# Transformer blocks with mixed attention, expert lookup and gated feed-forward layers

A Trainium2 kernel in raw Bass, and a series of changes to it. Each change is traced through the code, then its result is given.

The sync engine streams weight slots from HBM into a ring of six buffers, and the count `slot_begun` tells it when a buffer may be refilled. The tensor engine multiplies these slots with activations into PSUM banks, the scalar engine evicts many of the banks and applies activation functions, and the vector engine does norms, softmax arithmetic and residual sums. The expert phase and the feed-forward phase use three-term products: the scalar engine writes the high part of each weight half to `part_hi`, the vector engine writes the remainder to `part_lo`, and `passes` multiplies them with `u_hi`, `u_lo`, `w_hi` and `w_lo`. A half is 512 columns of a slot, and four halves are held at a time under the counts `hi_ready`, `lo_ready` and `half_begun`. Every order between engines comes from semaphore counts, most of them built from the indices of hardware loops.

## The inputs

The reference program's inputs, by name, type and shape:

~~~text
x: float32 [1, 256, 1024]
mem: float32 [1, 256, 1024]
g_mix: float32 [1, 1024]
w_in: float32 [1, 1024, 2560]
qg_dil: float32 [1, 64]
kg_dil: float32 [1, 64]
qg_moba: float32 [1, 64]
kg_moba: float32 [1, 64]
qg_mem: float32 [1, 64]
kg_mem: float32 [1, 64]
g_memtok: float32 [1, 1024]
w_mem_kv: float32 [1, 1024, 512]
og_dil: float32 [1, 384]
og_moba: float32 [1, 384]
og_mem: float32 [1, 256]
w_out: float32 [1, 1024, 1024]
g_ffn: float32 [1, 1024]
w_peer_q: float32 [1, 1024, 2048]
peer_subkeys_1: float32 [1, 8, 128, 128]
peer_subkeys_2: float32 [1, 8, 128, 128]
peer_u: float32 [1, 16384, 1024]
peer_v: float32 [1, 16384, 1024]
c_2: float32 [1, 1024]
positions_2: int32 [1, 256]
g_mix_2: float32 [2, 1024]
w_ada_2: float32 [2, 1024, 6144]
b_ada_2: float32 [2, 6144]
w_in_2: float32 [2, 1024, 6824]
b_fox_f_2: float32 [2, 8]
g_mla_q_2: float32 [2, 384]
w_mla_uq_2: float32 [2, 384, 768]
g_mla_kv_2: float32 [2, 256]
w_mla_ukv_2: float32 [2, 256, 1024]
w_o_fox_2: float32 [2, 512, 1024]
w_o_mla_2: float32 [2, 512, 1024]
w_o_sb_2: float32 [2, 512, 1024]
w_out_2: float32 [2, 1024, 1024]
g_ffn_2: float32 [2, 1024]
w_ffn_gate_2: float32 [2, 1024, 2816]
w_ffn_up_2: float32 [2, 1024, 2816]
w_ffn_down_2: float32 [2, 2816, 1024]
g_final_2: float32 [1024]
~~~

## The kernel

This version passes the check below. Parts that the changes do not touch are left out, as marked.

~~~python
import math
from contextlib import ExitStack
import numpy as np
import concourse.bass as bass
from concourse import mybir
F32 = mybir.dt.float32
F32R = mybir.dt.float32r
U32 = mybir.dt.uint32
I32 = mybir.dt.int32
ALU = mybir.AluOpType
ACT = mybir.ActivationFunctionType
AX_X = mybir.AxisListType.X
P = 128
D = 1024
DC = D // P
S = 256
HD = 64
EPS = 1e-6
NEG = -1e30
SCALE = 1.0 / math.sqrt(HD)
MLA_SCALE = 96 ** -0.5
NLAYER = 2
FT = 22
NKEY = 128
LOWEST = -3.0e38
RING = 6
W_IN_QK, W_IN_V, MEM_K, MEM_V, W_OUT1, PEER_Q = 14, 8, 2, 2, 8, 16
ADA = 48
PEER_SLOTS = 2 * NKEY
S_QK = 0
S_V = S_QK + W_IN_QK
S_MEM = S_V + W_IN_V
S_OUT1 = S_MEM + MEM_K + MEM_V
S_PQ = S_OUT1 + W_OUT1
S_PEER = S_PQ + PEER_Q
S_LAYER = S_PEER + PEER_SLOTS
PEER_HALVES, FFN_HALVES = 2 * PEER_SLOTS, 6 * FT
L_F, L_FQK, L_FV, L_KR, L_QL, L_KVL, L_SQK, L_SV, L_UQ, L_UK, L_UV, L_GATE, L_WO, L_OUT, L_FFN, L_SLOTS = (
    int(x) for x in np.cumsum([0, 1, 8, 4, 2, 3, 2, 8, 4, 4, 2, 2, 24, 12, 8, 3 * FT]))
NSLOT = S_LAYER + NLAYER * L_SLOTS
assert S_LAYER % RING == 0 and L_SLOTS % RING == 0
T_QK, T_V, T_MEM, T_PQ, T_KEYS, T_TURN, T_LAYER = (
    int(x) for x in np.cumsum([0, W_IN_QK, 4, 4, PEER_Q, 8, 3]))
LT_F, LT_FQK, LT_FV, LT_KR, LT_QL, LT_KVL, LT_SQK, LT_SV, LT_UQ, LT_UK, LT_UV, LT_GATE, L_TILES = (
    int(x) for x in np.cumsum([0, 1, 8, 2, 2, 3, 2, 8, 2, 8, 4, 2, 24]))
assert L_TILES % 2 == 0
N_X, N_MEM, N_GROUP, N_PEER, N_LAYER, L_NORMS = 0, 1, 2, 5, 6, 4
LN_MIX, LN_CQ, LN_CKV, LN_FFN = range(4)
HEADS1, HEADS2, SBH = 16, 16, 8
M_OUT1, L_MIX = 8, 32
C_ONES, C_BONES, C_IDENT, C_TRI, C_CAUS, C_CHNK, C_SB01, C_SBNEG, C_IOTA, C_IOTA16, C_INV, C_KEEP = (
    int(x) for x in np.cumsum([0, 128, 128, 128, 128, 384, 384, 384, 384, 128, 16, 2]))
E_DIST, E_LOGM, E_COLS = 0, 384, 768
# ... lines 54 to 93 left out
SLOPES = [2.0 ** (-8.0 * n / 12) for n in range(1, 13)]
DIL_SLOPES, MOBA_SLOPES = SLOPES[0::2], SLOPES[1::2]
V_GMIX, V_GMEM, V_GQK, V_OG, V_GFFN, V_C, V_GFIN, V_B2, V_LAYER = (
    int(x) for x in np.cumsum([0, 8, 8, 16, 8, 8, 8, 8, 2]))
VL_GMIX, VL_GFFN, VL_GQ, VL_GKV, VL_BADA, VL_BF, VL_COLS = (
    int(x) for x in np.cumsum([0, 8, 8, 3, 2, 48, 1]))
VN = V_B2 + 0
VN = V_LAYER + NLAYER * VL_COLS
def build(nc, stream, consts, early, vecs, x_in, mem_in, keys_in, pos_in, cond_in, sel_in, ada_in, out):
    with ExitStack() as ctx:
        def sb(name, shape, dt=F32):
            return ctx.enter_context(nc.sbuf_tensor(name, shape, dt))
        def sem(name):
            return ctx.enter_context(nc.semaphore(name))
# ... lines 108 to 133 left out
            def __init__(self):
                self.at = 0
# ... lines 136 to 178 left out
        G = arena[:, :].rearrange("p (i t) -> p i t", i=NKEY)
# ... lines 180 to 212 left out
        bank = [ctx.enter_context(nc.psum_tensor(f"bank{i}", [P, 512], F32)) for i in range(8)]
        ONES = cst[:, C_ONES:C_ONES + P]
        BONES = cst[:, C_BONES:C_BONES + P]
        IDENT = cst[:, C_IDENT:C_IDENT + P]
        TRI = cst[:, C_TRI:C_TRI + P]
# ... lines 218 to 292 left out
        def layer_col(n):
            return V_LAYER + n
        @block.sync
        def _(sp):
# ... lines 297 to 306 left out
            with sp.Fori(1, 1 + nfirst) as it:
                for s in range(RING):
                    sp.wait_ge(slot_begun, it * RING + (s + 2 - RING))
                    sp.dma_start(ring[:, s, :], stream[it * RING + s]).then_inc(loaded[s], 16)
            sp.wait_ge(mix_taken, M_OUT1)
            sp.dma_start(keysT, keys_in).then_inc(keys_loaded, 16)
            with sp.Fori(1 + nfirst, NSLOT // RING) as it:
                for s in range(RING):
                    sp.wait_ge(slot_begun, it * RING + (s + 2 - RING))
                    sp.dma_start(ring[:, s, :], stream[it * RING + s]).then_inc(loaded[s], 16)
            sp.wait_ge(fin_ready, 1)
            sp.dma_start(out, uT[:, :, :]).then_inc(stored, 16)
            sp.wait_ge(stored, 16)
        @block.tensor
        def _(pe):
            def slot(n, uses=0):
                pe.wait_ge(loaded[n % RING], (uses + (n // RING + 1)) * 16)
                return ring[:, n % RING, :]
            def free_bank(t, more=0):
                if not isinstance(more, int) or t >= 2:
                    pe.wait_ge(tile_out, more + (t - 1))
                return bank[t % 2]
            def linear(n, t, src, kc, uses=0, more=0, width=P):
                w = slot(n, uses)
                b = free_bank(t, more)
                for c in range(kc):
                    m = pe.matmul(b[0:width, 0:S], w[:, c * width:(c + 1) * width], src[:, c, :],
                                  start=c == 0, stop=c == kc - 1)
                    if c == 0:
                        m.then_inc(slot_begun, 1)
                m.then_inc(tile_full, 1)
                return m
            def tokens_major(n, t, src, kc, per, width, uses=0, more=0):
                for c in range(kc):
                    if c % per == 0:
                        w = slot(n + c // per, uses)
                    if c == 0:
                        pe.wait_ge(tile_out, more + t) if (t or not isinstance(more, int)) else None
                    for tt in range(2):
                        m = pe.matmul(bank[(t + tt) % 2][:, 0:width], src[:, c, tt * P:(tt + 1) * P],
                                      w[:, (c % per) * width:(c % per + 1) * width],
                                      start=c == 0, stop=c == kc - 1)
                        if c % per == 0 and tt == 0:
                            m.then_inc(slot_begun, 1)
                m.then_inc(tile_full, 2)
            def square_sum(k, chunks, more=0):
                pe.wait_ge(sq_ready, more + (k + 1))
                for c in range(chunks):
                    m = pe.matmul(bank[2][:, 0:S], ONES, sq[:, c, :], start=c == 0, stop=c == chunks - 1)
                m.then_inc(sum_ready, 1)
            def attention(heads, n0, pair0, kind, more=0, pmore=0):
                def c(m, v):
                    return m + v
                def scores(a):
                    pe.wait_ge(score_read, more + max(n0, n0 + a - 1)) if (a >= 2 or not isinstance(more, int)) else None
                    b = bank[2 + a % 2]
                    parts = kind(a)
                    for qt, lo, hi, col in ([(0, 0, 256, 0), (1, 0, 256, 256)] if heads[a][0]
                                            else [(0, 0, 128, 0), (1, 0, 256, 128)]):
                        for i, (lhs, rhs) in enumerate(parts):
                            m = pe.matmul(b[:, col:col + hi - lo], lhs(qt), rhs[:, lo:hi],
                                          start=i == 0, stop=i == len(parts) - 1)
                    m.then_inc(score_full, 1)
                def turn(a):
                    pe.wait_ge(prob_ready, more + n0 + a + 1)
                    if a >= 2 or not isinstance(more, int):
                        pe.wait_ge(pt_copied, more + max(n0, n0 + a - 1))
                    b, pr = bank[4 + a % 2], pr_sb[:, a % 3, :]
                    moves = ([(0, 0), (256, 128), (128, 256), (384, 384)] if heads[a][0]
                             else [(0, 0), (128, 128), (256, 256)])
                    for s, d in moves:
                        m = pe.transpose(b[:, d:d + P], pr[:, s:s + P], IDENT)
                    m.then_inc(pt_full, 1)
                def values(a):
                    full, v, h = heads[a]
                    pe.wait_ge(pt_copied, more + n0 + a + 1)
                    if a % 2 == 0 and (a >= 4 or not isinstance(pmore, int)):
                        pe.wait_ge(out_taken, pmore + max(pair0, pair0 + a // 2 - 1))
                    o = bank[6 + (a // 2) % 2][(a % 2) * HD:(a % 2 + 1) * HD, 0:S]
                    pt = pt_sb[:, a % 2, :]
                    pe.matmul(o, v[:, 0, h * HD:(h + 1) * HD], pt[:, 0:256], start=True, stop=False)
                    if full:
                        m = pe.matmul(o, v[:, 1, h * HD:(h + 1) * HD], pt[:, 256:512], start=False, stop=True)
                    else:
                        m = pe.matmul(o[:, P:S], v[:, 1, h * HD:(h + 1) * HD], pt[:, 256:384],
                                      start=False, stop=True)
                    m.then_inc(pv_full, 1)
                for a in range(len(heads) + 3):
                    if a < len(heads):
                        scores(a)
                    if 0 <= a - 2 < len(heads):
                        turn(a - 2)
                    if 0 <= a - 3:
                        values(a - 3)
# ... lines 401 to 426 left out
            pe.wait_ge(og_ready, 1)
            def mix(n, j, src, kc, c0=0, uses=0, more=0, base=0):
                w = slot(n, uses)
                if j >= 2 or not isinstance(more, int):
                    pe.wait_ge(mix_taken, more + (j - 1))
                for c in range(kc):
                    m = pe.matmul(bank[4 + j % 2][:, 0:S], w[:, (c0 + c) * P:(c0 + c + 1) * P], src[:, c, :],
                                  start=c == 0, stop=c == kc - 1)
                    if c == 0 and c0 == 0:
                        m.then_inc(slot_begun, 1)
                m.then_inc(mix_full, 1)
# ... lines 438 to 445 left out
            for j in range(8):
                tt, g0 = j // 4, (j % 4) * 4
                b = free_bank(T_KEYS + j)
                for g in range(4):
                    side, h = (g0 + g) // 8, (g0 + g) % 8
                    m = pe.matmul(b[:, g * P:(g + 1) * P], qry[:, 2 * h + side, tt * P:(tt + 1) * P],
                                  keysT[:, g0 + g, :], start=True, stop=True)
                m.then_inc(tile_full, 1)
            pe.wait_ge(picks_ready, 1)
            for k in range(3):
                b = free_bank(T_TURN + k)
                for tt in range(2):
                    m = pe.transpose(b[:, tt * P:(tt + 1) * P], picks[:, k, tt, :], IDENT)
                m.then_inc(tile_full, 1)
            pe.wait_ge(tile_out, T_LAYER)
            pe.drain().then_inc(pg_full, 2)
            with pe.Fori(0, S // 8) as it:
# ... lines 463 to 469 left out
            def zero_sums():
                pe.wait_ge(acc_zero, 1)
                for b in range(4):
                    pe.matmul(bank[4 + b][:, :], act2[:, 0, 0:P], cst[:, C_IDENT:C_IDENT + 512],
                              start=True, stop=False, skip_group_check=True)
            def passes(h, before, outs, u, l, **flags):
                pe.wait_ge(lo_ready, before + (h + 1))
                for c in range(4):
                    cc = (h % 2) * 4 + c
                    hi = part_hi[:, h % 4, c * P:(c + 1) * P]
                    lo = part_lo[:, h % 4, c * P:(c + 1) * P]
                    o, first, last = outs(cc)
                    m = pe.matmul(o, hi, u(cc), start=first, stop=False, **flags)
                    if c == 0 and h % 2 == 0:
                        m.then_inc(slot_begun, 1)
                    m = pe.matmul(o, hi, l(cc), start=False, stop=False, **flags)
                    if c == 0:
                        m.then_inc(half_begun, 1)
                    m = pe.matmul(o, lo, u(cc), start=False, stop=last, **flags)
                return m
            def expert_act(i, k, turns):
                more = turns * 6
                if not isinstance(more, int) or i >= 2:
                    pe.wait_ge(gelu_done, more + i)
                for h in (2 * k, 2 * k + 1):
                    m = passes(h, turns * 24, lambda c: (bank[i % 2][:, 0:S], c == 0, c == DC - 1),
                               lambda c: u_hi[:, c, :], lambda c: u_lo[:, c, :])
                m.then_inc(a_full, 1)
            def expert_sum(i, k, turns):
                pe.wait_ge(w_ready, turns * 6 + (i + 1))
                for h in (2 * k, 2 * k + 1):
                    m = passes(h, turns * 24, lambda c: (bank[4 + c // 2][:, (c % 2) * S:(c % 2 + 1) * S], False, False),
                               lambda c: w_hi[:, i % 2, :], lambda c: w_lo[:, i % 2, :], skip_group_check=True)
                m.then_inc(y_step, 1)
            zero_sums()
            pe.wait_ge(pg_out, S // 4 + 2)
            pe.wait_ge(usplit_ready, 1)
            expert_act(0, 0, 0)
            with pe.Fori(0, (NKEY - 2) // 6) as it:
                for r in range(1, 7):
                    expert_act(r, 2 * r - 1, it)
                    expert_sum(r - 1, 2 * r, it)
            i = NKEY - 1
            expert_act(i, 2 * i - 1, 0)
            expert_sum(i - 1, 2 * i, 0)
            expert_sum(i, 2 * i + 1, 0)
            with pe.Fori(0, NLAYER) as l:
                uses, tiles = l * (L_SLOTS // RING), l * L_TILES
                def lin(n, t, src, kc, width=P):
                    linear(S_LAYER + n, T_LAYER + t, src, kc, uses, tiles, width)
                square_sum(N_LAYER + LN_MIX, DC, l * L_NORMS)
                pe.wait_ge(u_ready, l * 2 + 4)
                lin(L_F, LT_F, uT, DC, 8)
                for j in range(8):
                    lin(L_FQK + j, LT_FQK + j, uT, DC)
                tokens_major(S_LAYER + L_FV, T_LAYER + LT_FV, uT, DC, 2, 512, uses, tiles)
                for n0, t0, k in ((L_KR, LT_KR, 2), (L_QL, LT_QL, 3), (L_KVL, LT_KVL, 2), (L_SQK, LT_SQK, 8)):
                    for j in range(k):
                        lin(n0 + j, t0 + j, uT, DC)
                tokens_major(S_LAYER + L_SV, T_LAYER + LT_SV, uT, DC, 2, 512, uses, tiles)
                square_sum(N_LAYER + LN_CQ, 3, l * L_NORMS)
                square_sum(N_LAYER + LN_CKV, 2, l * L_NORMS)
                pe.wait_ge(cq_ready, l + 1)
                for j in range(8):
                    w = slot(S_LAYER + L_UQ + j // 2, uses)
                    b = free_bank(T_LAYER + LT_UQ + j, tiles)
                    for c in range(3):
                        m = pe.matmul(b[:, 0:S], w[:, ((j % 2) * 3 + c) * P:((j % 2) * 3 + c + 1) * P], qlT[:, c, :],
                                      start=c == 0, stop=c == 2)
                        if c == 0 and j % 2 == 0:
                            m.then_inc(slot_begun, 1)
                    m.then_inc(tile_full, 1)
                for j in range(4):
                    w = slot(S_LAYER + L_UK + j // 2, uses)
                    b = free_bank(T_LAYER + LT_UK + j, tiles)
                    for c in range(2):
                        m = pe.matmul(b[:, 0:S], w[:, ((j % 2) * 2 + c) * P:((j % 2) * 2 + c + 1) * P], kvlT[:, c, :],
                                      start=c == 0, stop=c == 1)
                        if c == 0 and j % 2 == 0:
                            m.then_inc(slot_begun, 1)
                    m.then_inc(tile_full, 1)
                tokens_major(S_LAYER + L_UV, T_LAYER + LT_UV, kvlT, 2, 1, 512, uses, tiles)
                with pe.Fori(0, 24 // RING) as it:
                    for s in range(RING):
                        linear(S_LAYER + L_GATE + s, T_LAYER + LT_GATE + s, uT, DC, uses + it, tiles + it * RING)
                pe.wait_ge(cum_ready, l + 1)
                pe.wait_ge(sel_loaded, 16)
                pe.wait_ge(rot_ready, l + 1)
                def kind2(a):
                    h = a % 8
                    p0, r0 = (h % 2) * HD, (h % 4) * 32
                    if a < 8:
                        return [(lambda q: fqk[p0:p0 + HD, h // 2, q * P:(q + 1) * P], fqk[p0:p0 + HD, 4 + h // 2, :]),
                                (lambda q: sel[0:8, h * P:(h + 1) * P], ncum[0:8, 1, :])]
                    return [(lambda q: uq[p0:p0 + HD, h // 2, q * P:(q + 1) * P], ukT[p0:p0 + HD, h // 2, :]),
                            (lambda q: qrT[r0:r0 + 32, h // 4, q * P:(q + 1) * P], krT[r0:r0 + 32, 0, :])]
                attention([(False, f_v if a < 8 else m_v, a % 8) for a in range(16)], HEADS1, 8, kind2,
                          l * HEADS2, l * 12)
                def sb_z(b):
                    if b >= 2:
# ... lines 570 to 577 left out
                def sb_suffix(b):
# ... lines 579 to 582 left out
                    pe.matmul(o[:, 256:384], TRI, s_[:, 256:384], start=True, stop=True)
                    pe.matmul(o[:, 0:256], TRI, s_[:, 0:256], start=True, stop=False)
                    pe.matmul(o[:, P:S], ONES, s_[:, 256:384], start=False, stop=True).then_inc(c_full, 1)
                def sb_values(b):
                    pe.wait_ge(a_ready, l * SBH + b + 1)
# ... lines 588 to 590 left out
                    a_ = e_sb[:, b % 3, :]
                    pe.matmul(o, s_v[:, 0, b * HD:(b + 1) * HD], a_[:, 0:256], start=True, stop=False)
                    pe.matmul(o[:, P:S], s_v[:, 1, b * HD:(b + 1) * HD], a_[:, 256:384],
                              start=False, stop=True).then_inc(sbpv_full, 1)
                for b in range(SBH + 2):
                    if b < SBH:
                        sb_z(b)
                    if 0 <= b - 1 < SBH:
                        sb_suffix(b - 1)
                    if b >= 2:
                        sb_values(b - 2)
                for br in range(3):
                    if br == 0:
                        pe.wait_ge(out_taken, l * 12 + 8 + 12)
                    for j in range(8):
                        mix(S_LAYER + L_WO + br * 4 + j // 2, M_OUT1 + br * 8 + j, yT[:, br * 4:br * 4 + 4, :], 4,
                            (j % 2) * 4, uses, l * L_MIX)
                pe.wait_ge(merged_ready, l + 1)
                for j in range(8):
                    mix(S_LAYER + L_OUT + j, M_OUT1 + 24 + j, merged, DC, 0, uses, l * L_MIX)
                square_sum(N_LAYER + LN_FFN, DC, l * L_NORMS)
                pe.wait_ge(usplit_ready, l + 2)
                before = l * FFN_HALVES + PEER_HALVES
                def ffn_in(k, b, before):
                    for h in (2 * k, 2 * k + 1):
                        m = passes(h, before, lambda c: (bank[b][:, 0:S], c == 0, c == DC - 1),
                                   lambda c: u_hi[:, c, :], lambda c: u_lo[:, c, :])
                    return m
                def ffn_up(f, k, more, before):
                    if f >= 2:
                        pe.wait_ge(silu_done, more + (f - 1))
                    ffn_in(k, 2 * (f % 2), before).then_inc(g_full, 1)
                    if f >= 2:
                        pe.wait_ge(h_ready, more + (f - 1))
                    ffn_in(k + 1, 1 + 2 * (f % 2), before).then_inc(up_full, 1)
                def ffn_down(f, k, more, before):
                    pe.wait_ge(h_ready, more + (f + 1))
                    for h in (2 * k, 2 * k + 1):
                        m = passes(h, before,
                                   lambda c: (bank[4 + c // 2][:, (c % 2) * S:(c % 2 + 1) * S], False, False),
                                   lambda c: w_hi[:, f % 2, :], lambda c: w_lo[:, f % 2, :], skip_group_check=True)
                    m.then_inc(d_step, 1)
                ffn_up(0, 0, l * FT, before)
                pe.wait_ge(mix_taken, l * L_MIX + M_OUT1 + L_MIX)
                pe.wait_ge(acc_zero, l + 2)
                for b in range(4):
                    pe.matmul(bank[4 + b][:, :], wgt2[:, 1, 0:P], cst[:, C_IDENT:C_IDENT + 512],
                              start=True, stop=False, skip_group_check=True)
                ffn_up(1, 2, l * FT, before)
                ffn_down(0, 4, l * FT, before)
                with pe.Fori(0, (FT - 2) // 2) as it:
                    for r in (2, 3):
                        ffn_up(r, 3 * r - 1, l * FT + it * 2, before + it * 12)
                        ffn_down(r - 1, 3 * r + 1, l * FT + it * 2, before + it * 12)
                ffn_down(FT - 1, 3 * FT - 1, l * FT, before)
            square_sum(N_LAYER + NLAYER * L_NORMS, DC)
        @block.scalar
        def _(act):
            def evict(t, dst, more=0, func=ACT.Copy, scale=1.0, bias=0.0, width=S, rows=P, cols=None):
                act.wait_ge(tile_full, more + (t + 1))
                src = bank[t % 2][0:rows, 0:width]
                return act.activation(dst, src, func, scale=scale, bias=bias).then_inc(tile_out, 1)
            def take_root(k, width, more=0):
                act.wait_ge(sum_ready, more + (k + 1))
                act.activation(root[:, 0:S], bank[2][:, 0:S], ACT.Sqrt, scale=1.0 / width,
                               bias=small[:, 0:1]).then_inc(root_ready, 1)
            def attention(fulls, n0, more=0):
                def exps(a):
                    act.wait_ge(max_ready, more + n0 + a + 1)
                    if a >= 3 or not isinstance(more, int):
                        act.wait_ge(pt_full, more + max(n0, n0 + a - 2))
                    w = 256 if fulls[a] else 128
                    for qt in range(2):
                        lo, hi = (0, w) if qt == 0 else (w, w + 256)
                        m = act.activation(pr_sb[:, a % 3, lo:hi], sc_sb[:, a % 3, lo:hi], ACT.Exp,
                                           bias=small[:, 8 + 2 * (a % 3) + qt:9 + 2 * (a % 3) + qt],
                                           accum_out=small[:, 16 + 2 * (a % 3) + qt:17 + 2 * (a % 3) + qt])
                    m.then_inc(exp_done, 1)
                def copy(a):
                    act.wait_ge(pt_full, more + n0 + a + 1)
                    if a >= 2 or not isinstance(more, int):
                        act.wait_ge(pv_full, more + max(n0, n0 + a - 1))
                    w = 512 if fulls[a] else 384
                    act.activation(pt_sb[:, a % 2, 0:w], bank[4 + a % 2][:, 0:w], ACT.Copy).then_inc(pt_copied, 1)
                for a in range(len(fulls) + 2):
                    if a < len(fulls):
                        exps(a)
                    if a >= 2:
                        copy(a - 2)
# ... lines 680 to 720 left out
            def gelu(i, more):
# ... lines 722 to 724 left out
                act.activation(act2[:, i % 2, :], bank[i % 2][:, 0:S], ACT.Gelu).then_inc(gelu_done, 1)
            def split_slot(n, k, uses, before):
                act.wait_ge(loaded[n % RING], (uses + (n // RING + 1)) * 16)
                for h in (2 * k, 2 * k + 1):
                    if h >= 4 or not isinstance(before, int):
                        act.wait_ge(half_begun, before + (h - 2))
                    act.activation(part_hi[:, h % 4, :], ring[:, n % RING, (h % 2) * 512:(h % 2 + 1) * 512],
                                   ACT.Copy).then_inc(hi_ready, 1)
            def high_parts(k, turns):
                split_slot(S_PEER + k, k, turns * 2, turns * 24)
            act.drain().then_inc(gelu_done, 1)
# ... lines 736 to 759 left out
            with act.Fori(0, NLAYER) as l:
                tiles = l * L_TILES
                def ev(t, dst, **kw):
                    return evict(T_LAYER + t, dst, tiles, **kw)
                take_root(N_LAYER + LN_MIX, D, l * L_NORMS)
                ev(LT_F, fb[0:8, 0, :], rows=8, func=ACT.Identity, bias=small[0:8, 1:2])
                for j in range(8):
                    ev(LT_FQK + j, fqk[:, j, :], scale=SCALE if j < 4 else 1.0)
                for tt in range(2):
                    ev(LT_FV + tt, f_v[:, tt, :], width=512)
                for j in range(2):
                    ev(LT_KR + j, kr_raw[:, j, :])
                for j in range(3):
                    ev(LT_QL + j, qlT[:, j, :])
                for j in range(2):
                    ev(LT_KVL + j, kvlT[:, j, :])
                act.activation(fb[0:8, 1, :], fb[0:8, 0, :], ACT.Abs)
                act.drain()
                act.activation(fb[0:8, 2, :], fb[0:8, 1, :], ACT.Exp, scale=-1.0)
                act.drain()
                act.activation(fb[0:8, 3, :], fb[0:8, 2, :], ACT.Ln, bias=1.0).then_inc(f_ready, 1)
                for j in range(8):
                    ev(LT_SQK + j, sqk[:, j, :], scale=SCALE if j < 4 else 1.0)
                for tt in range(2):
                    ev(LT_SV + tt, s_v[:, tt, :], width=512)
                take_root(N_LAYER + LN_CQ, 384, l * L_NORMS)
                take_root(N_LAYER + LN_CKV, 256, l * L_NORMS)
                for j in range(8):
                    ev(LT_UQ + j, uq[:, j, :], scale=MLA_SCALE)
                for j in range(4):
                    ev(LT_UK + j, ukT[:, j, :])
                for tt in range(2):
                    ev(LT_UV + tt, m_v[:, tt, :], width=512)
                with act.Fori(0, 24 // RING) as it:
                    for s in range(RING):
                        evict(T_LAYER + LT_GATE + s, gates[:, bass.ds(it * RING + s, 1), :].rearrange("p a b -> p (a b)"),
                              tiles + it * RING, func=ACT.Sigmoid)
                attention([False] * 16, HEADS1, l * HEADS2)
                def sb_logs(b):
                    act.wait_ge(abs_ready, l * SBH + b + 1)
                    e = e_sb[:, b % 3, :]
                    act.activation(e, e, ACT.Exp, scale=-1.0)
                    act.drain()
                    act.activation(e, e, ACT.Ln, bias=1.0).then_inc(ln_ready, 1)
                def sb_exp(b):
                    act.wait_ge(ex_ready, l * SBH + b + 1)
                    act.activation(e_sb[:, b % 3, :], z_sb[:, b % 3, :], ACT.Exp).then_inc(a_ready, 1)
                for b in range(SBH + 1):
                    if b < SBH:
                        sb_logs(b)
                    if b >= 1:
                        sb_exp(b - 1)
                take_root(N_LAYER + LN_FFN, D, l * L_NORMS)
                def silu(f, more):
                    act.wait_ge(g_full, more + (f + 1))
                    if f >= 2:
                        act.wait_ge(h_ready, more + (f - 1))
                    act.activation(act2[:, f % 2, :], bank[2 * (f % 2)][:, 0:S], ACT.Silu).then_inc(silu_done, 1)
                uses, before = l * (L_SLOTS // RING), l * FFN_HALVES + PEER_HALVES
                def ffn_high(k, it=0):
                    split_slot(S_LAYER + L_FFN + k, k, uses + it, before + it * 12)
                for k in range(5):
                    ffn_high(k)
                    if k in (2, 4):
                        silu(k // 2 - 1, l * FT)
                with act.Fori(0, (FT - 2) // 2) as it:
                    for r in (2, 3):
                        for k in range(3 * r - 1, 3 * r + 2):
                            ffn_high(k, it)
                        silu(r, l * FT + it * 2)
                ffn_high(3 * FT - 1)
            take_root(N_LAYER + NLAYER * L_NORMS, D)
        @block.vector
        def _(v):
            def squares(src, chunks):
                v.tensor_tensor(sq[:, 0:chunks, :], src, src, ALU.mult).then_inc(sq_ready, 1)
# ... lines 836 to 849 left out
            def attention(heads, n0, pair0, mask, dst, more=0, pmore=0):
                def top(a):
                    v.wait_ge(score_full, more + n0 + a + 1)
                    if a >= 3 or not isinstance(more, int):
                        v.wait_ge(exp_done, more + max(n0, n0 + a - 2))
                    v.memset(small[:, 63:64], 0.0)
                    full = heads[a]
                    w = 256 if full else 128
                    mx = small[:, 24 + 2 * (a % 3):26 + 2 * (a % 3)]
                    b = bank[2 + a % 2]
                    if full:
                        v.tensor_copy(sc_sb[:, a % 3, :], b[:, :])
                        m = v.tensor_reduce(mx, b[:, :].rearrange("p (q k) -> p q k", q=2), AX_X, ALU.max)
                    else:
                        for qt in range(2):
                            lo, hi = (0, w) if qt == 0 else (w, w + 256)
                            m = v.tensor_tensor_reduce(sc_sb[:, a % 3, lo:hi], b[:, lo:hi], mask(a)[:, lo:hi],
                                                       1.0, LOWEST, ALU.add, ALU.max, mx[:, qt:qt + 1])
                    m.then_inc(score_read, 1)
                    v.drain()
                    v.tensor_scalar(small[:, 8 + 2 * (a % 3):10 + 2 * (a % 3)], mx, -1.0, None, ALU.mult)\
                        .then_inc(max_ready, 1)
                def normalise(a):
                    v.wait_ge(exp_done, more + n0 + a + 1)
                    r = small[:, 32 + 2 * (a % 3):34 + 2 * (a % 3)]
                    v.reciprocal(r, small[:, 16 + 2 * (a % 3):18 + 2 * (a % 3)])
                    v.drain()
                    w = 256 if heads[a] else 128
                    for qt in range(2):
                        lo, hi = (0, w) if qt == 0 else (w, w + 256)
                        pr = pr_sb[:, a % 3, lo:hi]
                        m = v.tensor_scalar(pr, pr, r[:, qt:qt + 1], None, ALU.mult)
                    m.then_inc(prob_ready, 1)
                def take(a):
                    v.wait_ge(pv_full, more + n0 + a + 1)
                    v.tensor_copy(dst(a // 2), bank[6 + (a // 2) % 2][:, 0:S]).then_inc(out_taken, 1)
                for a in range(len(heads) + 4):
                    if a < len(heads):
                        top(a)
                    if 0 <= a - 1 < len(heads):
                        normalise(a - 1)
                    if 0 <= a - 4 < len(heads) and (a - 4) % 2:
                        take(a - 4)
# ... lines 893 to 998 left out
            v.tensor_tensor(picks[:, 2, :, :].rearrange("p t (h k) -> p (t h) k", h=8), bests.rearrange("p a b c -> p (a b) c"),
                            gsum.rearrange("p a b -> p (a b)").unsqueeze(2).to_broadcast([P, 16, 16]),
                            ALU.mult).then_inc(picks_ready, 1)
            v.wait_ge(tile_out, T_LAYER)
            with v.Fori(0, S // 8) as it:
                for q in range(2):
# ... lines 1005 to 1019 left out
            v.drain()
            v.tensor_tensor(u_lo[:, :, :], uT[:, :, :], u_hi[:, :, :], ALU.subtract).then_inc(usplit_ready, 1)
            def rest_of_slot(n, k, before):
                for h in (2 * k, 2 * k + 1):
                    v.wait_ge(hi_ready, before + (h + 1))
                    v.tensor_tensor(part_lo[:, h % 4, :], ring[:, n % RING, (h % 2) * 512:(h % 2 + 1) * 512],
                                    part_hi[:, h % 4, :], ALU.subtract).then_inc(lo_ready, 1)
            def low_parts(k, turns):
                rest_of_slot(S_PEER + k, k, turns * 24)
            def weigh(i, more, gi):
# ... lines 1030 to 1075 left out
            MAGIC = 12582912.0
# ... lines 1077 to 1098 left out
            with v.Fori(0, NLAYER) as l:
                def lv(n, w=1):
                    return vec[:, bass.ds(l * VL_COLS + (V_LAYER + n), w)]
                def flat(a):
                    return a.rearrange("p a b -> p (a b)")
                def modc(n):
                    return flat(mod[:, bass.ds(l, 1), n:n + 1])
# ... lines 1106 to 1111 left out
                v.drain()
                norm(N_LAYER + LN_MIX, xT[:, :, :], lambda c: gm[:, c:c + 1], uT, DC, l * L_NORMS, u_ready,
                     lambda c: vec[:, c:c + 1])
                v.wait_ge(f_ready, l + 1)
                v.scalar_tensor_tensor(fb[0:8, 4, :], fb[0:8, 0, :], 0.0, fb[0:8, 3, :], ALU.min, ALU.subtract)
                v.drain()
                v.tensor_tensor_scan(ncum[0:8, 0, :], tab[0:8, 5, :],
# ... lines 1119 to 1121 left out
                v.wait_ge(rope_ready, 1)
                v.wait_ge(tile_out, l * L_TILES + T_LAYER + LT_KVL + 2)
                v.tensor_tensor(kr_raw[:, 0, :], kr_raw[:, 0, :], cosT[:, :], ALU.mult)
                v.tensor_tensor(kr_raw[:, 1, :], kr_raw[:, 1, :], sinT[:, :], ALU.mult)
                v.drain()
                v.tensor_tensor(krT[:, 0, :], kr_raw[:, 0, :], kr_raw[:, 1, :], ALU.add)
                norm(N_LAYER + LN_CQ, qlT, lambda c: small[:, 2 + c:3 + c], qlT, 3, l * L_NORMS)
                v.drain()
                norm(N_LAYER + LN_CKV, kvlT, lambda c: small[:, 5 + c:6 + c], kvlT, 2, l * L_NORMS, cq_ready)
                v.wait_ge(tile_out, l * L_TILES + T_LAYER + LT_UQ + 8)
                for k in range(2):
                    v.tensor_tensor(uq[:, 4 + k, :], uq[:, 4 + k, :], cosT[:, :], ALU.mult)
                    v.tensor_tensor(uq[:, 6 + k, :], uq[:, 6 + k, :], sinT[:, :], ALU.mult)
                v.drain()
                for k in range(2):
                    m = v.tensor_tensor(qrT[:, k, :], uq[:, 4 + k, :], uq[:, 6 + k, :], ALU.add)
                m.then_inc(rot_ready, 1)
                attention([False] * 16, HEADS1, 8,
                          lambda a: cst[:, C_CAUS:C_CAUS + 384] if a < 8 else cst[:, C_CHNK:C_CHNK + 384],
                          lambda p: yT[:, p, :], l * HEADS2, l * 12)
                def take_z(b):
                    v.wait_ge(z_full, l * SBH + b + 1)
                    if b >= 3:
                        v.wait_ge(sbpv_full, l * SBH + b - 2)
                    z = z_sb[:, b % 3, :]
                    v.tensor_copy(z, bank[2 + b % 2][:, 0:384]).then_inc(z_copied, 1)
                    v.drain()
                    v.scalar_tensor_tensor(e_sb[:, b % 3, :], z, -1.0, z, ALU.mult, ALU.max).then_inc(abs_ready, 1)
                def softplus(b):
                    v.wait_ge(ln_ready, l * SBH + b + 1)
                    z, s_ = z_sb[:, b % 3, :], sp_sb[:, b % 3, :]
                    if b >= 3:
                        v.wait_ge(c_full, l * SBH + b - 2)
# ... lines 1155 to 1159 left out
                def exponent(b):
                    v.wait_ge(c_full, l * SBH + b + 1)
                    z = z_sb[:, b % 3, :]
                    v.tensor_tensor(z, z, bank[4 + b % 2][:, 0:384], ALU.subtract).then_inc(ex_ready, 1)
                take_z(0)
                for b in range(SBH + 2):
# ... lines 1166 to 1175 left out
                for br in range(3):
                    for j in range(8):
                        jj = br * 8 + j
                        v.wait_ge(mix_full, l * L_MIX + M_OUT1 + jj + 1)
                        if jj == 0:
                            v.wait_ge(tile_out, l * L_TILES + T_LAYER + L_TILES)
                        dst = merged[:, j, :] if br == 0 else prod[:, 0, :]
                        v.tensor_tensor(dst, bank[4 + jj % 2][:, 0:S], gates[:, jj, :], ALU.mult).then_inc(mix_taken, 1)
                        if br:
                            v.drain()
# ... lines 1186 to 1190 left out
                v.drain()
                norm(N_LAYER + LN_FFN, xT[:, :, :], lambda c: gm[:, 8 + c:9 + c], uT, DC, l * L_NORMS, u_ready,
                     lambda c: vec[:, 24 + c:25 + c])
                v.memset(wgt2[:, 1, 0:P], 0.0)
                v.drain().then_inc(acc_zero, 1)
                v.tensor_copy(u_hi[:, :, :], uT[:, :, :])
                v.drain()
                v.tensor_tensor(u_lo[:, :, :], uT[:, :, :], u_hi[:, :, :], ALU.subtract).then_inc(usplit_ready, 1)
                def hidden(f, more):
                    v.wait_ge(up_full, more + (f + 1))
                    v.wait_ge(silu_done, more + (f + 1))
                    if f >= 2:
                        v.wait_ge(d_step, more + (f - 1))
                    v.tensor_tensor(wgt2[:, f % 2, :], bank[1 + 2 * (f % 2)][:, 0:S], act2[:, f % 2, :], ALU.mult)
                    v.drain()
                    v.tensor_copy(w_hi[:, f % 2, :], wgt2[:, f % 2, :])
                    v.drain()
                    v.tensor_tensor(w_lo[:, f % 2, :], wgt2[:, f % 2, :], w_hi[:, f % 2, :], ALU.subtract)\
                        .then_inc(h_ready, 1)
                def ffn_low(k, it=0):
                    rest_of_slot(S_LAYER + L_FFN + k, k, l * FFN_HALVES + PEER_HALVES + it * 12)
                for k in range(6):
                    ffn_low(k)
                    if k in (3, 5):
                        hidden(k // 2 - 1, l * FT)
                with v.Fori(0, (FT - 2) // 2) as it:
                    for r in (2, 3):
                        for k in range(3 * r, 3 * r + 3):
                            ffn_low(k, it)
                        hidden(r, l * FT + it * 2)
                v.wait_ge(d_step, l * FT + FT)
                for c in range(DC):
                    v.scalar_tensor_tensor(xT[:, c, :], bank[4 + c // 2][:, (c % 2) * S:(c % 2 + 1) * S],
                                           vec[:, 40 + c:41 + c], xT[:, c, :], ALU.mult, ALU.add)
                v.drain()
            norm(N_LAYER + NLAYER * L_NORMS, xT[:, :, :], lambda c: vec[:, V_GFIN + c:V_GFIN + c + 1], uT, DC, 0,
                 fin_ready)
def feature_tile(w):
    k, m = w.shape
    return w.reshape(k // P, P, m).transpose(1, 0, 2).reshape(P, -1)
def weight_stream(i):
    out = np.zeros((NSLOT, P, 1024), np.float32)
    at = [0]
    def put(block):
        out[at[0], :, :block.shape[1]] = block
        at[0] += 1
    def tiles(w, per=1):
        for j in range(0, w.shape[1], P * per):
            put(np.concatenate([feature_tile(w[:, j + t * P:j + (t + 1) * P]) for t in range(per)], axis=1))
    def chunks(w, per):
        for c in range(0, w.shape[0], P * per):
            put(feature_tile(w[c:c + P * per]))
# ... lines 1243 to 1262 left out
    for l in range(NLAYER):
# ... lines 1264 to 1268 left out
        tiles(np.tile(kr, (1, 4)))
        tiles(np.tile(np.concatenate([kr[:, 16:], kr[:, :16]], axis=1), (1, 4)))
# ... lines 1271 to 1295 left out
def columns(a):
    return a.reshape(-1, P).T
def vectors(i):
    out = np.zeros((P, VN), np.float32)
    def put(at, a):
        out[:a.shape[0], at:at + a.shape[1]] = a
# ... lines 1302 to 1304 left out
    for n, k in (("qg_dil", 3), ("kg_dil", 3), ("qg_moba", 3), ("kg_moba", 3), ("qg_mem", 2), ("kg_mem", 2)):
        put(at, np.tile(i[n][0], (k, 2)).T)
# ... lines 1307 to 1320 left out
def token_chunks(a):
    return np.ascontiguousarray(a.T.reshape(DC, P, S).transpose(1, 0, 2))
def kernel(**inputs):
# ... lines 1324 to 1342 left out
    args = [nc.dram_tensor(n, a.shape, mybir.dt.from_np(a.dtype), kind="ExternalInput").ap() for n, a in arrays.items()]
    out = nc.dram_tensor("out_dram", (P, DC, S), F32, kind="ExternalOutput").ap()
# ... lines 1345 to 1349 left out
~~~

## The check

Each version is built for the chip and then run in the instruction-level simulator with its race detector on. The run must end, and the outputs must be finite and agree with the reference within bounds. A version can fail by a data race (a PSUM bank conflict among them), a semaphore race, a deadlock, NaN or inf, wrong values, a read of memory that it has not written, or a refusal by the build. The simulator fills memory that was never written with NaN and refuses most reads of bytes that still belong to an earlier tile.

## Change 1, to the kernel above

~~~diff
--- before.py
+++ after.py
@@ -34,7 +34,8 @@
 S_PQ = S_OUT1 + W_OUT1
 S_PEER = S_PQ + PEER_Q
 S_LAYER = S_PEER + PEER_SLOTS
-PEER_HALVES, FFN_HALVES = 2 * PEER_SLOTS, 6 * FT
+PEER_HALVES, GATE_HALVES, FFN_HALVES = 2 * PEER_SLOTS, 2 * 24, 6 * FT
+L_HALVES = GATE_HALVES + FFN_HALVES
 L_F, L_FQK, L_FV, L_KR, L_QL, L_KVL, L_SQK, L_SV, L_UQ, L_UK, L_UV, L_GATE, L_WO, L_OUT, L_FFN, L_SLOTS = (
     int(x) for x in np.cumsum([0, 1, 8, 4, 2, 3, 2, 8, 4, 4, 2, 2, 24, 12, 8, 3 * FT]))
 NSLOT = S_LAYER + NLAYER * L_SLOTS
@@ -549,9 +550,15 @@
                             m.then_inc(slot_begun, 1)
                     m.then_inc(tile_full, 1)
                 tokens_major(S_LAYER + L_UV, T_LAYER + LT_UV, kvlT, 2, 1, 512, uses, tiles)
+                pe.wait_ge(usplit_ready, l * 2 + 2)
                 with pe.Fori(0, 24 // RING) as it:
                     for s in range(RING):
-                        linear(S_LAYER + L_GATE + s, T_LAYER + LT_GATE + s, uT, DC, uses + it, tiles + it * RING)
+                        b = free_bank(T_LAYER + LT_GATE + s, tiles + it * RING)
+                        for h in (2 * s, 2 * s + 1):
+                            m = passes(h, l * L_HALVES + it * 12 + PEER_HALVES,
+                                       lambda c: (b[:, 0:S], c == 0, c == DC - 1),
+                                       lambda c: u_hi[:, c, :], lambda c: u_lo[:, c, :])
+                        m.then_inc(tile_full, 1)
                 pe.wait_ge(cum_ready, l + 1)
                 pe.wait_ge(sel_loaded, 16)
                 pe.wait_ge(rot_ready, l + 1)
@@ -609,8 +616,8 @@
                 for j in range(8):
                     mix(S_LAYER + L_OUT + j, M_OUT1 + 24 + j, merged, DC, 0, uses, l * L_MIX)
                 square_sum(N_LAYER + LN_FFN, DC, l * L_NORMS)
-                pe.wait_ge(usplit_ready, l + 2)
-                before = l * FFN_HALVES + PEER_HALVES
+                pe.wait_ge(usplit_ready, l * 2 + 3)
+                before = l * L_HALVES + (PEER_HALVES + GATE_HALVES)
                 def ffn_in(k, b, before):
                     for h in (2 * k, 2 * k + 1):
                         m = passes(h, before, lambda c: (bank[b][:, 0:S], c == 0, c == DC - 1),
@@ -788,12 +795,22 @@
                     ev(LT_UQ + j, uq[:, j, :], scale=MLA_SCALE)
                 for j in range(4):
                     ev(LT_UK + j, ukT[:, j, :])
+                uses = l * (L_SLOTS // RING)
+                def gate_high(k, it=0):
+                    split_slot(S_LAYER + L_GATE + k, k, uses + it, l * L_HALVES + PEER_HALVES + it * 12)
+                gate_high(0)
                 for tt in range(2):
                     ev(LT_UV + tt, m_v[:, tt, :], width=512)
-                with act.Fori(0, 24 // RING) as it:
+                gate_high(1)
+                with act.Fori(0, 24 // RING - 1) as it:
                     for s in range(RING):
+                        gate_high(s + 2, it)
                         evict(T_LAYER + LT_GATE + s, gates[:, bass.ds(it * RING + s, 1), :].rearrange("p a b -> p (a b)"),
                               tiles + it * RING, func=ACT.Sigmoid)
+                for j in range(24 - RING, 24):
+                    if j + 2 < 24:
+                        gate_high(j + 2)
+                    ev(LT_GATE + j, gates[:, j, :], func=ACT.Sigmoid)
                 attention([False] * 16, HEADS1, l * HEADS2)
                 def sb_logs(b):
                     act.wait_ge(abs_ready, l * SBH + b + 1)
@@ -815,7 +832,7 @@
                     if f >= 2:
                         act.wait_ge(h_ready, more + (f - 1))
                     act.activation(act2[:, f % 2, :], bank[2 * (f % 2)][:, 0:S], ACT.Silu).then_inc(silu_done, 1)
-                uses, before = l * (L_SLOTS // RING), l * FFN_HALVES + PEER_HALVES
+                before = l * L_HALVES + (PEER_HALVES + GATE_HALVES)
                 def ffn_high(k, it=0):
                     split_slot(S_LAYER + L_FFN + k, k, uses + it, before + it * 12)
                 for k in range(5):
@@ -1136,6 +1153,12 @@
                 for k in range(2):
                     m = v.tensor_tensor(qrT[:, k, :], uq[:, 4 + k, :], uq[:, 6 + k, :], ALU.add)
                 m.then_inc(rot_ready, 1)
+                v.tensor_copy(u_hi[:, :, :], uT[:, :, :])
+                v.drain()
+                v.tensor_tensor(u_lo[:, :, :], uT[:, :, :], u_hi[:, :, :], ALU.subtract).then_inc(usplit_ready, 1)
+                with v.Fori(0, 24 // RING) as it:
+                    for s in range(RING):
+                        rest_of_slot(S_LAYER + L_GATE + s, s, l * L_HALVES + it * 12 + PEER_HALVES)
                 attention([False] * 16, HEADS1, 8,
                           lambda a: cst[:, C_CAUS:C_CAUS + 384] if a < 8 else cst[:, C_CHNK:C_CHNK + 384],
                           lambda p: yT[:, p, :], l * HEADS2, l * 12)
@@ -1208,7 +1231,7 @@
                     v.tensor_tensor(w_lo[:, f % 2, :], wgt2[:, f % 2, :], w_hi[:, f % 2, :], ALU.subtract)\
                         .then_inc(h_ready, 1)
                 def ffn_low(k, it=0):
-                    rest_of_slot(S_LAYER + L_FFN + k, k, l * FFN_HALVES + PEER_HALVES + it * 12)
+                    rest_of_slot(S_LAYER + L_FFN + k, k, l * L_HALVES + (PEER_HALVES + GATE_HALVES) + it * 12)
                 for k in range(6):
                     ffn_low(k)
                     if k in (3, 5):
~~~

The gate projections now run as three-term high/low products through `passes`, with weight halves split by `split_slot` and `rest_of_slot`, and semaphore counts shifted by `GATE_HALVES`. Two things are to be checked: whether the waits on `half_begun`, `lo_ready`, `tile_out` and `usplit_ready` can all be met in every engine's program order, and whether `u_hi`, `u_lo`, `part_hi` and `part_lo` are rewritten only after their last reads.

`usplit_ready` gets 1 before the layers and two in each, so `l * 2 + 2` and `l * 2 + 3` ask for 2 to 5. In layer 0 gate tile j has index 91 + j, and `free_bank` asks for 90 + j evictions, through gate tile j - 2. `gate_high(1)` waits for half 0 of tile 0; both `LT_UV` evictions precede it and make `tile_out` 91. `gate_high(j + 2)` waits for half 2j + 2, of tile j + 1, before tile j is evicted. That half needs tile j - 1 evicted and the split in `gate_high(j + 1)`, both issued earlier. `rest_of_slot` precedes the vector engine's attention and waits only on `hi_ready`, so each `lo_ready` count arrives.

Half h overwrites `part_hi[:, h % 4, :]` once half h - 3 has begun. The Trainium skill's TensorE page has matmuls complete in program order, so half h - 4 is read; half h - 3's `lo_ready` wait covers the vector read. `part_lo` is rewritten behind `hi_ready`. The gate copy into `u_hi` follows `f_ready`, behind all earlier passes; the FFN copy follows `mix_full`, behind 24 gate tiles.

Verdict: it passes the check.

Result: the version passed the check.

## Change 2, on top of change 1

~~~diff
--- before.py
+++ after.py
@@ -797,11 +797,11 @@
                     ev(LT_UK + j, ukT[:, j, :])
                 uses = l * (L_SLOTS // RING)
                 def gate_high(k, it=0):
-                    split_slot(S_LAYER + L_GATE + k, k, uses + it, l * L_HALVES + PEER_HALVES + it * 12)
+                    split_slot(S_LAYER + L_GATE + k, k, uses + it, l * L_HALVES + it * 12 + PEER_HALVES)
                 gate_high(0)
+                gate_high(1)
                 for tt in range(2):
                     ev(LT_UV + tt, m_v[:, tt, :], width=512)
-                gate_high(1)
                 with act.Fori(0, 24 // RING - 1) as it:
                     for s in range(RING):
                         gate_high(s + 2, it)
~~~

The scalar engine's `gate_high(1)` moves ahead of the two `LT_UV` evictions, and the terms of the count in `gate_high` are reordered. Two things are to be checked: whether every `half_begun` count awaited in `gate_high(1)` is reachable before the `LT_UV` evictions raise `tile_out`, and whether the reordered expression gives `split_slot` the same count for each `l` and `it`.

`gate_high(1)` splits halves 2 and 3, and `split_slot` holds each with `act.wait_ge(half_begun, before + (h - 2))`. With l = 0 the base is 512, the number of expert halves. Half 2 asks for 512, which the expert phase has supplied. Half 3 asks for 513, which half 0 of gate tile 0 raises in `passes`.

Before that half the tensor engine calls `free_bank(T_LAYER + LT_GATE + s, tiles + it * RING)`. T_LAYER is 49 and LT_GATE is 42, so tile 91 waits for `tile_out` of 90. The scalar engine has evicted 49 tiles before the layer and 40 in it, through `LT_UK`, which makes 89. The next eviction is the first of `LT_UV`, and it now stands behind `gate_high(1)` in scalar program order. Half 3 waits for half 0, half 0 waits for that eviction, and the eviction waits behind half 3.

The reordered sum keeps its terms, 180 * l, 12 * it and 512, so `split_slot` gets the same count. The circle closes in layer 0.

Verdict: it deadlocks.

Result: the version deadlocked.

~~~text
DeadlockException: Deadlock detected!
simulate(): machine quiescent with 7 timeline(s) still parked — deadlock:
  Core 0: ACT waits for PE, PE waits for ACT.
  The program has branches, so an instruction said to be still to come may never run.
  Core 0: ACT is stuck at I-4209 (Activation, kernel.py:738): half_slot_begun (Sem140) is 512 and must be >= 513. PE I-2011 (Matmult, kernel.py:486) would add 1, but comes 2 instructions after I-7154, where PE is stuck; 35 more instructions would add to it.
  Core 0: PE is stuck at I-7154 (FusedRegOps, just before kernel.py:483): tile_evicted (Sem120) is 89 and must be >= 90. ACT I-4014 (Activation, kernel.py:659) adds 1 on each pass of its loop, and ACT is stuck in that loop at I-4209; 53 more instructions would add to it.
[cut]
~~~

## Change 3, on top of change 1

This one passes the check and is taken as given; later changes start from it.

~~~diff
--- before.py
+++ after.py
@@ -550,12 +550,13 @@
                             m.then_inc(slot_begun, 1)
                     m.then_inc(tile_full, 1)
                 tokens_major(S_LAYER + L_UV, T_LAYER + LT_UV, kvlT, 2, 1, 512, uses, tiles)
-                pe.wait_ge(usplit_ready, l * 2 + 2)
+                before = l * L_HALVES + PEER_HALVES
                 with pe.Fori(0, 24 // RING) as it:
+                    pe.wait_ge(usplit_ready, l * 2 + 2)
                     for s in range(RING):
                         b = free_bank(T_LAYER + LT_GATE + s, tiles + it * RING)
                         for h in (2 * s, 2 * s + 1):
-                            m = passes(h, l * L_HALVES + it * 12 + PEER_HALVES,
+                            m = passes(h, before + it * 12,
                                        lambda c: (b[:, 0:S], c == 0, c == DC - 1),
                                        lambda c: u_hi[:, c, :], lambda c: u_lo[:, c, :])
                         m.then_inc(tile_full, 1)
@@ -1158,7 +1159,7 @@
                 v.tensor_tensor(u_lo[:, :, :], uT[:, :, :], u_hi[:, :, :], ALU.subtract).then_inc(usplit_ready, 1)
                 with v.Fori(0, 24 // RING) as it:
                     for s in range(RING):
-                        rest_of_slot(S_LAYER + L_GATE + s, s, l * L_HALVES + it * 12 + PEER_HALVES)
+                        rest_of_slot(S_LAYER + L_GATE + s, s, l * L_HALVES + PEER_HALVES + it * 12)
                 attention([False] * 16, HEADS1, 8,
                           lambda a: cst[:, C_CAUS:C_CAUS + 384] if a < 8 else cst[:, C_CHNK:C_CHNK + 384],
                           lambda p: yT[:, p, :], l * HEADS2, l * 12)
~~~

## Change 4, on top of change 3

~~~diff
--- before.py
+++ after.py
@@ -550,9 +550,9 @@
                             m.then_inc(slot_begun, 1)
                     m.then_inc(tile_full, 1)
                 tokens_major(S_LAYER + L_UV, T_LAYER + LT_UV, kvlT, 2, 1, 512, uses, tiles)
+                pe.wait_ge(usplit_ready, l * 2 + 2)
                 before = l * L_HALVES + PEER_HALVES
                 with pe.Fori(0, 24 // RING) as it:
-                    pe.wait_ge(usplit_ready, l * 2 + 2)
                     for s in range(RING):
                         b = free_bank(T_LAYER + LT_GATE + s, tiles + it * RING)
                         for h in (2 * s, 2 * s + 1):
~~~

The tensor engine's wait on `usplit_ready` moves from inside the gate loop to just before it, so it runs once per layer. Two things are to be checked: whether that one wait orders every gate read of `u_hi` and `u_lo` after the vector writes of the same layer, and whether the count built from `before` and `it` matches the `lo_ready` increments in each turn.

The vector engine copies `uT` into `u_hi`, drains, and signals `usplit_ready` from the subtraction into `u_lo`, so one increment covers both buffers. The count before the gate split is 1 in layer 0 and 3 in layer 1; the wait asks for 2 and 4, so an earlier split cannot meet it. It now stands ahead of `with pe.Fori(0, 24 // RING) as it:`, and all 48 gate halves follow it in tensor program order. The next copy into `u_hi`, for the FFN, comes after `v.wait_ge(mix_full, l * L_MIX + M_OUT1 + jj + 1)`. The mixes follow the gate tiles on the tensor engine, whose matmuls complete in program order by the Trainium skill's TensorE page. The buffers therefore keep their contents for all four turns.

`before` is 512 in layer 0 and 692 in layer 1. Turn `it` asks `lo_ready` for before + 12 * it + 1 to before + 12 * it + 12, ending at 560 and 740. `rest_of_slot` makes 12 increments per turn over the same four turns, and the FFN base `l * L_HALVES + (PEER_HALVES + GATE_HALVES)` starts at 560 and 740. Each awaited count is the increment of its own half.

Verdict: it passes the check.

Result: the version passed the check.
